# Attention tail and output projection: the PE order of the group-A PV products, and the split of the filler work

A Trainium2 kernel in Tile, reviewed for correctness before it was run.

## The reference

~~~python
import math
import jax, jax.numpy as jnp
from jax import lax
import numpy as np
D_MODEL = 1024
BATCH = 1
SEQ = 512
DEPTH = 1
PLE_DIM = 256
HEAD_DIM = 64
A_Q_HEADS = 8
A_KV_HEADS = 2
A_GROUP = A_Q_HEADS // A_KV_HEADS
A_WINDOW = 128
B_HEADS = 8
B_PATTERNS = ((128, 1), (512, 4), (2048, 16))
N_HEADS_TOTAL = A_Q_HEADS + B_HEADS
A_Q = A_Q_HEADS * HEAD_DIM
A_KV = A_KV_HEADS * HEAD_DIM
B_W = B_HEADS * HEAD_DIM
D_IN = A_Q + 2 * A_KV + 3 * B_W
D_MIX = A_Q + B_W
D_FF = 2816
NUM_BUCKETS = 32
MAX_DISTANCE = 2048
BLOCK = 128
EPS = 1e-6
NEG_INF = -1e30
kernel_name = "hymba_swa_sink_dilated_macaron_layer"
def rms_norm(x, g):
    xf = x.astype(jnp.float32)
    y = xf * lax.rsqrt(jnp.mean(xf * xf, axis=-1, keepdims=True) + EPS)
    return (y * g.astype(jnp.float32)).astype(x.dtype)
def swiglu(x, w_gu, w_down):
    g, u = jnp.split(x @ w_gu, 2, axis=-1)
    return (jax.nn.silu(g) * u) @ w_down
def t5_bucket(dist):
    max_exact = NUM_BUCKETS // 2
    n = jnp.maximum(dist, 0)
    nf = jnp.maximum(n, 1).astype(jnp.float32)
    large = max_exact + (jnp.log(nf / max_exact) / math.log(MAX_DISTANCE / max_exact)
                         * (NUM_BUCKETS - max_exact)).astype(jnp.int32)
    large = jnp.minimum(large, NUM_BUCKETS - 1)
    return jnp.where(n < max_exact, n, large)
def banded_attention(q, k, v, rel_bias, max_dist, stride):
    n, L, hkv, grp, dh = q.shape
    bq = math.gcd(L, BLOCK)
    nb = L // bq
    nk = bq + max_dist
    pad = ((0, 0), (max_dist, 0), (0, 0), (0, 0))
    k_pad = jnp.pad(k, pad)
    v_pad = jnp.pad(v, pad)
    key_idx = jnp.arange(nb)[:, None] * bq + jnp.arange(nk)[None, :]
    kb = k_pad[:, key_idx]
    vb = v_pad[:, key_idx]
    qb = q.reshape(n, nb, bq, hkv, grp, dh)
    logits = jnp.einsum('nbqhgd,nbkhd->nbhgqk', qb, kb,
                        preferred_element_type=jnp.float32) * (dh ** -0.5)
    rel = jnp.arange(bq)[:, None] + max_dist - jnp.arange(nk)[None, :]
    bias = rel_bias[t5_bucket(rel * stride)].astype(jnp.float32)
    bias = bias.reshape(bq, nk, hkv, grp).transpose(2, 3, 0, 1)
    in_band = (rel >= 0) & (rel <= max_dist)
    key_pos = key_idx - max_dist
    valid = in_band[None] & (key_pos >= 0)[:, None, :]
    logits = jnp.where(valid[None, :, None, None], logits + bias, NEG_INF)
    m = jnp.max(logits, axis=-1)
    pr = jnp.exp(logits - m[..., None])
    s = jnp.sum(pr, axis=-1)
    o = jnp.einsum('nbhgqk,nbkhd->nbqhgd', pr, vb.astype(jnp.float32))
    o = o.reshape(n, L, hkv, grp, dh)
    m = m.transpose(0, 1, 4, 2, 3).reshape(n, L, hkv, grp)
    s = s.transpose(0, 1, 4, 2, 3).reshape(n, L, hkv, grp)
    return o, m, s
def to_classes(t, r):
    b, s = t.shape[:2]
    rest = t.shape[2:]
    t = jnp.moveaxis(t.reshape((b, s // r, r) + rest), 2, 1)
    return t.reshape((b * r, s // r) + rest)
def from_classes(t, b, r):
    n, L = t.shape[:2]
    rest = t.shape[2:]
    t = jnp.moveaxis(t.reshape((b, r, L) + rest), 1, 2)
    return t.reshape((b, L * r) + rest)
def sink_swa_gqa(q_a, k_a, v_a, sinks, rel_bias_a):
    b, s, _ = q_a.shape
    q = q_a.reshape(b, s, A_KV_HEADS, A_GROUP, HEAD_DIM)
    k = k_a.reshape(b, s, A_KV_HEADS, HEAD_DIM)
    v = v_a.reshape(b, s, A_KV_HEADS, HEAD_DIM)
    o, m, den = banded_attention(q, k, v, rel_bias_a, A_WINDOW - 1, 1)
    sink = sinks.reshape(A_KV_HEADS, A_GROUP).astype(jnp.float32)
    m_all = jnp.maximum(m, sink)
    scale = jnp.exp(m - m_all)
    total = den * scale + jnp.exp(sink - m_all)
    o = o * (scale / total)[..., None]
    return o.reshape(b, s, A_Q)
def dilated_mixture(q_b, k_b, v_b, rel_bias_b):
    b, s, _ = q_b.shape
    q = q_b.reshape(b, s, B_HEADS, 1, HEAD_DIM)
    k = k_b.reshape(b, s, B_HEADS, HEAD_DIM)
    v = v_b.reshape(b, s, B_HEADS, HEAD_DIM)
    outs, maxes, dens = [], [], []
    for window, dil in B_PATTERNS:
        o, m, den = banded_attention(to_classes(q, dil), to_classes(k, dil), to_classes(v, dil),
                                     rel_bias_b, window // dil, dil)
        outs.append(from_classes(o, b, dil))
        maxes.append(from_classes(m, b, dil))
        dens.append(from_classes(den, b, dil))
    m_stack = jnp.stack(maxes)
    m_all = jnp.max(m_stack, axis=0)
    w = jnp.exp(m_stack - m_all)
    num = jnp.sum(w[..., None] * jnp.stack(outs), axis=0)
    den_all = jnp.sum(w * jnp.stack(dens), axis=0)
    return (num / den_all[..., None]).reshape(b, s, B_W)
def setup_inputs(seed: int = 0) -> dict:
    key = jax.random.key(seed)
    ks = jax.random.split(key, 24)
    f32 = jnp.float32
    def w(k, shape, fan_in):
        return jax.random.normal(k, shape, f32) * (fan_in ** -0.5)
    def gain(k, shape):
        return 1.0 + 0.05 * jax.random.normal(k, shape, f32)
    def small(k, shape, scale=0.02):
        return scale * jax.random.normal(k, shape, f32)
    D = D_MODEL
    return {
        "x": jax.random.normal(ks[0], (BATCH, SEQ, D), f32),
        "p": jax.random.normal(ks[1], (DEPTH, BATCH, SEQ, PLE_DIM), f32),
        "rel_bias": small(ks[2], (NUM_BUCKETS, N_HEADS_TOTAL), 0.5),
        "ffn1_pre_g": gain(ks[3], (DEPTH, D)),
        "ffn1_w_gu": w(ks[4], (DEPTH, D, 2 * D_FF), D),
        "ffn1_w_down": w(ks[5], (DEPTH, D_FF, D), D_FF),
        "ffn1_post_g": gain(ks[6], (DEPTH, D)),
        "attn_pre_g": gain(ks[7], (DEPTH, D)),
        "w_in": w(ks[8], (DEPTH, D, D_IN), D),
        "b_in": small(ks[9], (DEPTH, D_IN)),
        "sinks": small(ks[10], (DEPTH, A_Q_HEADS), 0.5),
        "w_out": w(ks[11], (DEPTH, D_MIX, D), D_MIX),
        "b_out": small(ks[12], (DEPTH, D)),
        "attn_post_g": gain(ks[13], (DEPTH, D)),
        "ffn2_pre_g": gain(ks[14], (DEPTH, D)),
        "ffn2_w_gu": w(ks[15], (DEPTH, D, 2 * D_FF), D),
        "ffn2_w_down": w(ks[16], (DEPTH, D_FF, D), D_FF),
        "ffn2_post_g": gain(ks[17], (DEPTH, D)),
        "ple_pre_g": gain(ks[18], (DEPTH, D)),
        "w_ple_gate": w(ks[19], (DEPTH, D, D), D),
        "w_ple_proj": w(ks[20], (DEPTH, PLE_DIM, D), PLE_DIM),
        "ple_post_g": gain(ks[21], (DEPTH, D)),
    }
def reference(x, p, rel_bias, ffn1_pre_g, ffn1_w_gu, ffn1_w_down, ffn1_post_g,
              attn_pre_g, w_in, b_in, sinks, w_out, b_out, attn_post_g,
              ffn2_pre_g, ffn2_w_gu, ffn2_w_down, ffn2_post_g,
              ple_pre_g, w_ple_gate, w_ple_proj, ple_post_g):
    h = x
    splits = [A_Q, A_Q + A_KV, A_Q + 2 * A_KV, A_Q + 2 * A_KV + B_W, A_Q + 2 * A_KV + 2 * B_W]
    for i in range(DEPTH):
        f = swiglu(rms_norm(h, ffn1_pre_g[i]), ffn1_w_gu[i], ffn1_w_down[i])
        h = h + 0.5 * rms_norm(f, ffn1_post_g[i])
        z = rms_norm(h, attn_pre_g[i]) @ w_in[i] + b_in[i]
        q_a, k_a, v_a, q_b, k_b, v_b = jnp.split(z, splits, axis=-1)
        out_a = sink_swa_gqa(q_a, k_a, v_a, sinks[i], rel_bias[:, :A_Q_HEADS])
        out_b = dilated_mixture(q_b, k_b, v_b, rel_bias[:, A_Q_HEADS:])
        mix = jnp.concatenate([out_a, out_b], axis=-1).astype(x.dtype)
        att = mix @ w_out[i] + b_out[i]
        h = h + rms_norm(att, attn_post_g[i])
        f = swiglu(rms_norm(h, ffn2_pre_g[i]), ffn2_w_gu[i], ffn2_w_down[i])
        h = h + 0.5 * rms_norm(f, ffn2_post_g[i])
        gate = jax.nn.sigmoid(rms_norm(h, ple_pre_g[i]) @ w_ple_gate[i])
        e = p[i] @ w_ple_proj[i]
        h = h + rms_norm(gate * e, ple_post_g[i])
    return h
_drawn_inputs = setup_inputs
def setup_inputs(seed=0):
    import zlib
    import numpy as np
    out = dict(_drawn_inputs(seed))
    spreads = {}
    factors = {'sinks': 8.0,
     'ffn2_pre_g': 2.912,
     'ffn2_post_g': 4.168,
     'ple_pre_g': 19.184,
     'ple_post_g': 3.035}
    for name, (base, spread) in spreads.items():
        noise = np.random.default_rng([zlib.crc32(name.encode()), seed]).standard_normal(out[name].shape)
        drawn = base * np.exp(spread * noise) if base else spread * noise
        out[name] = __import__('jax').numpy.asarray(drawn.astype(out[name].dtype))
    for name, factor in factors.items():
        out[name] = (out[name] * factor).astype(out[name].dtype)
    return out
~~~

## The kernel before

This version passed the check below.

Parts that the change does not touch are left out, as marked.

~~~python
import math
from contextlib import ExitStack
import numpy as np
import concourse.bass as bass
import concourse.tile as tile
from concourse import mybir
from concourse.masks import make_identity
from concourse._compat import with_exitstack
F32 = mybir.dt.float32
F32R = mybir.dt.float32r
AF = mybir.ActivationFunctionType
ALU = mybir.AluOpType
S, D, FF, DIN = 512, 1024, 2816, 2304
P, NT, NK, NFF = 128, 4, 8, 22
EPS = 1e-6
MASKED = -8e30
QA, KA, VA, QB, KB = 0, 4, 5, 6, 10
VB_COL = 1792
NPAIR, LAST = 11, 3
SUMS_AT = [3 + 3 * m // 2 for m in range(NPAIR)]
def _buckets(n):
    d = np.arange(n)
# ... lines 23 to 25 left out
def bias_constants():
    b = _buckets(512)
    out = []
    for n in (640, 384):
        pick = np.zeros((32, n), np.float32)
        add = np.full((8, n), MASKED, np.float32)
        for r in range(n):
            d = r - 127 if r < n - 1 else -1
            if n == 640:
                c = int(0 <= d <= 128) + int(d >= 0 and d % 4 == 0) + int(d >= 0 and d % 16 == 0)
            else:
                c = int(0 <= d <= 127)
# ... lines 38 to 43 left out
def hybrid_layer(ctx: ExitStack, tc: tile.TileContext, x, p, rel_bias, ffn1_pre_g, ffn1_w_gu, ffn1_w_down,
# ... lines 45 to 48 left out
    pool = ctx.enter_context(tc.tile_pool(name="sb", bufs=1))
    hpool = ctx.enter_context(tc.tile_pool(name="hp", bufs=1))
    psp = ctx.enter_context(tc.tile_pool(name="ps", bufs=1, space=bass.MemoryType.PSUM))
    ctx.enter_context(tc.manual_schedule(engines={mybir.EngineType.PE}))
    def sb(shape, dt, name):
        return pool.tile(shape, dt, name=name, tag=name)
    def dram(ap, offset, dims):
        return bass.AP(tensor=ap.tensor, offset=offset, ap=dims)
    PS = psp.tile([P, 8, 512], F32, name="banks", tag="banks")
    XH = sb([P, NK, 512], F32R, "xh")
    XL = sb([P, NK, 512], F32R, "xl")
    H1 = sb([P, NFF, 512], F32R, "hb")
    WR = sb([P, 8, 1024], F32R, "wr")
    RAW = sb([P, 4, 1024], F32, "raw")
    FB = sb([P, 6656], F32, "fb")
    BC = sb([P, 3, 1024], F32, "bc")
# ... lines 65 to 81 left out
    def lower(dt, name):
        cur["t"] = hpool.tile([P, NFF, 512], dt, name=name, tag="lower")
# ... lines 84 to 91 left out
    W = {}
# ... lines 93 to 144 left out
    def prep(key, slot):
        if key[0][0] in "abAceB" and len(key[0]) == 2 and key[0] != "vb":
            return operand(key, slot)
        hi, lo = slot
# ... lines 149 to 166 left out
    def pick(key):
        down = key[0][0] in "abcAeB" and key[0][1] in "12"
        second = down and key[0][0] in "acB"
        mine = free if down and not (second and key[1] >= NPAIR - LAST) else [a for a in free if not in_x(a)]
        if key[0] == "ple":
            mine = [a for a in free if in_x(a)]
        if second and NPAIR - LAST - 2 <= key[1] < NPAIR - LAST:
            mine = sorted(mine, key=lambda a: not in_x(a))
        if not mine:
# ... lines 176 to 179 left out
    def pump():
        while todo and free:
            slot = pick(todo[0])
            if slot is None:
# ... lines 184 to 272 left out
    def gu_half(ffn, ff, slot, cols, mid=None):
        ps = slot2(slot)
        for i, kind in enumerate("gu"):
            w = W[(kind + ffn, ff)]
            for k in range(NK):
                wstat(ps[:, i, cols], w, k, cols, k == 0, k == NK - 1)
            if i == 0 and cols.stop == 512:
                release(("g" + ffn, ff))
            if i == 0 and mid:
                mid()
    def gu_evac(ffn, ff, slot):
# ... lines 284 to 301 left out
    def pair_sums(n, m):
        raw, o = pair_raw(m), FB[:, 4096:6656]
        b11, b12, b21, b22 = (raw[:, i * 512:(i + 1) * 512] for i in range(4))
        for i, (x1, x2, op) in enumerate(((b11, b22, ALU.add), (b21, b11, ALU.subtract), (b12, b22, ALU.subtract),
                                          (b11, b12, ALU.add), (b21, b22, ALU.add))):
            nc.vector.tensor_tensor(o[:, i * 512:(i + 1) * 512], x1, x2, op=op)
# ... lines 308 to 311 left out
    HEAD_FF = 3
# ... lines 313 to 334 left out
    def e_tile(n, t):
        ps = slot2(t)
        for k in range(2):
            c = (2 * k + t) * P
            w = W[("ple", k)]
            for j, (a, b) in enumerate(((0, w[0]), (0, w[1]), (512, w[0]))):
                for i in range(2):
                    mm(ps[:, i, :], eslot[n][:, a + c:a + c + P], b[:, i * 512:(i + 1) * 512], k + j == 0, k + j == 3)
# ... lines 343 to 580 left out
    MH, ML = H0[:, 6:14, :], H1[:, 6:14, :]
    VAT = H0[:, 4:6, :].rearrange("p a (b g s c) -> p (a b) g s c", b=2, g=2, s=2)
# ... lines 583 to 607 left out
    OWN = [slice(0, 64), slice(64, 128)]
# ... lines 609 to 613 left out
        for j in range(2):
            nc.vector.scalar_tensor_tensor(q[OWN[1 - j], j, :], PS[OWN[j], bank, :], bfeat[OWN[j], f:f + 1],
                                           f32(q[OWN[j], j, :]), op0=ALU.add, op1=ALU.subtract)
    @sooner
    def k_evac(slot, f, bank):
        kh, kl = heads(slot[0]), heads(slot[1])
        for j in range(2):
            nc.scalar.activation(kh[OWN[j], j, :], PS[OWN[j], bank, :], AF.Identity, bias=bfeat[OWN[j], f:f + 1])
        for j in range(2):
            nc.vector.scalar_tensor_tensor(kl[OWN[j], j, :], PS[OWN[j], bank, :], bfeat[OWN[j], f:f + 1],
                                           f32(kh[OWN[j], j, :]), op0=ALU.add, op1=ALU.subtract)
        for kk in (kh, kl):
            for j in range(2):
                nc.sync.dma_start(f32(kk[OWN[1 - j], j, :]), f32(kk[OWN[j], j, :]))
    @sooner
    def va_evac(bank):
        raw = FB[:, 3072:3584]
        nc.scalar.activation(raw, PS[:, bank, :], AF.Identity, bias=bfeat[:, VA:VA + 1])
        return raw
    def va_transpose(raw, bank):
        for t in range(NT):
            nc.tensor.transpose(PS[:, bank, t * P:(t + 1) * P], raw[:, t * P:(t + 1) * P], ident)
        v = PS[:, bank, :].rearrange("p (t g c) -> p t g c", t=4, g=2)
        nc.scalar.copy(VAT[:, :, :, 0, :], v)
        nc.vector.tensor_tensor(VAT[:, :, :, 1, :], v, f32(VAT[:, :, :, 0, :]), op=ALU.subtract)
    OFFB = [0, 128, 384, 768]
    def back(a, c0, c1):
        v = a[:, c0:c1]
        return bass.AP(tensor=v.tensor, offset=v.offset + c1 - c0 - 1, ap=[v.ap[0], [-1, c1 - c0]])
    def stats(n):
        i = cnt.setdefault("st", 0)
        cnt["st"] += 1
        return small[:, 32 + (i % 8) * 4:32 + (i % 8) * 4 + n]
    def qk_b(s, j):
        q, kh, kl = heads(qslot[s % 2])[:, j, :], heads(kslot[s % 2][0])[:, j, :], heads(kslot[s % 2][1])[:, j, :]
        Pm = FB[:, j * 1280:(j + 1) * 1280]
        tb = tab(s)[:, j * 512:(j + 1) * 512]
        nm, rs = stats(4), stats(4)
        for i in range(NT):
            w = max(256, (i + 1) * P)
            o = (PS[:, 3, 0:256], PS[:, 3, 256:512], PS[:, 4, 0:384], PS[:, 5, :])[i]
            qi = q[:, i * P:(i + 1) * P]
            mm(o, qi, kh[:, :w], True, False)
            mm(o, qi, kl[:, :w], False, True)
        for i in range(NT):
            o = (PS[:, 3, 0:256], PS[:, 3, 256:512], PS[:, 4, 0:384], PS[:, 5, :])[i]
            n = (i + 1) * P
            pi = Pm[:, OFFB[i]:OFFB[i] + n]
            nc.vector.tensor_tensor_reduce(out=pi, in0=o[:, :n], in1=back(tb, 0, (i + 1) * P), scale=-0.125,
                                           scalar=3.0e38, op0=ALU.add, op1=ALU.min, accum_out=nm[:, i:i + 1])
            nc.scalar.activation(pi, pi, AF.Exp, bias=nm[:, i:i + 1], scale=-1.0, accum_out=rs[:, i:i + 1])
        nc.vector.reciprocal(rs, rs)
        for i in range(NT):
            pi = Pm[:, OFFB[i]:OFFB[i] + (i + 1) * P]
            nc.vector.tensor_scalar(pi, pi, rs[:, i:i + 1], None, op0=ALU.mult)
    def tr_b(s, j):
        Pm = FB[:, j * 1280:(j + 1) * 1280]
        def blk(i, kb):
            return Pm[:, OFFB[i] + kb * P:OFFB[i] + (kb + 1) * P]
        hi, lo = pt_b[(2 * s + j) % 3]
        for kb, bank, base in ((2, 2, -256), (0, 6, 0), (1, 7, -128), (3, 7, 0)):
            for i in range(kb, NT):
                c = base + i * P
                nc.tensor.transpose(PS[:, bank, c:c + P], blk(i, kb), ident)
        bh, bl = ptb2[0][:, (j % 2) * 256:(j % 2 + 1) * 256], ptb2[1][:, (j % 2) * 256:(j % 2 + 1) * 256]
        split(PS[:, 2, 0:256], bh, bl)
        split(flat(PS[:, 6:8, :]), hi, lo)
        return hi, lo, bh, bl
    def pv_b(s, j, pt):
        hi, lo, bh, bl = pt
        h = 2 * s + j
        o = PS[:, 2, :]
        parts = [(0, hi, 0, 512, 0), (1, hi, 512, 384, 128), (2, bh, 0, 256, 256), (3, hi, 896, 128, 384)]
        n = 0
        for kb, t, c, w, oc in parts:
            v = vtile(kb)[:, h, :, :].rearrange("p s c -> p (s c)")
            for src in ((hi, lo) if kb != 2 else (bh, bl)):
                mm(o[:, oc:oc + w], v, src[:, c:c + w], n == 0, n == 7)
                n += 1
        b_evac(s, j, o)
    @first
    def b_evac(s, j, o):
        tmp = FB[0:64, 3072 + j * 1024:3072 + j * 1024 + 512]
        raw = FB[j * 64:(j + 1) * 64, 2560:3072]
        nc.scalar.copy(tmp, o[64:128, :])
        nc.vector.tensor_tensor(raw, o[0:64, :], tmp, op=ALU.add)
        if j == 1:
            mix_split(s)
    @first
    def mix_split(s):
        raw = FB[:, 2560:3072]
        nc.scalar.copy(MH[:, s, :], raw)
        nc.vector.tensor_tensor(ML[:, s, :], raw, f32(MH[:, s, :]), op=ALU.subtract)
    @first
    def split(v, hi, lo):
        nc.scalar.copy(hi, v)
        nc.vector.tensor_tensor(lo, v, f32(hi), op=ALU.subtract)
    BLK = [(0, 0), (1, 0), (1, 1), (2, 1), (2, 2), (3, 2), (3, 3)]
    def qk_a(s, j):
        g = (s - 4) // 2
        h = 2 * (s - 4) + j
        q, kh, kl = heads(qslot[s % 2])[:, j, :], heads(kslot[0][0])[:, g, :], heads(kslot[0][1])[:, g, :]
        Pm = pa(s, j)
        tb = tab(s)[:, j * 256:(j + 1) * 256]
        nm, rs = stats(4), stats(4)
        es = stats(4)
        def sview(i):
            return PS[:, 4 + i // 2, (i % 2) * 256:(i % 2 + 1) * 256]
        for i in range(NT):
            k0 = max(0, i - 1) * P
            qi = q[:, i * P:(i + 1) * P]
            mm(sview(i), qi, kh[:, k0:k0 + 256], True, False)
            mm(sview(i), qi, kl[:, k0:k0 + 256], False, True)
        for i in range(NT):
            n = 128 if i == 0 else 256
            c = 0 if i == 0 else i * 256 - 128
            pi = Pm[:, c:c + n]
            nc.vector.tensor_tensor_reduce(out=pi, in0=sview(i)[:, :n], in1=back(tb, 0, n), scale=-0.125,
                                           scalar=nsink[:, h:h + 1], op0=ALU.add, op1=ALU.min,
                                           accum_out=nm[:, i:i + 1])
            nc.scalar.activation(pi, pi, AF.Exp, bias=nm[:, i:i + 1], scale=-1.0, accum_out=rs[:, i:i + 1])
        nc.scalar.activation(es, nm, AF.Exp, bias=psink[:, h:h + 1])
        nc.vector.tensor_tensor(rs, rs, es, op=ALU.add)
        nc.vector.reciprocal(rs, rs)
        for i in range(NT):
            n = 128 if i == 0 else 256
            c = 0 if i == 0 else i * 256 - 128
            pi = Pm[:, c:c + n]
            nc.vector.tensor_scalar(pi, pi, rs[:, i:i + 1], None, op0=ALU.mult)
    PTA = [ht(10), ht(8)]
    def tr_a(s, n):
        blks = range(0, 4) if n == 0 else range(4, 7)
        for b in blks:
            for j in range(2):
                c = (b - blks[0]) * 256 + j * P
                nc.tensor.transpose(PS[:, 6 + c // 512, c % 512:c % 512 + P], pa(s, j)[:, b * P:(b + 1) * P], ident)
        w = len(blks) * 256
        v = flat(PS[:, 6:8, :])[:, :w]
        hi, lo = PTA[n][0][:, :w], PTA[n][1][:, :w]
        split(v, hi, lo)
    def pv_a(s):
        g = (s - 4) // 2
        for n, (i, kb) in enumerate(BLK):
            o = PS[:, 2 + i // 2, (i % 2) * 256:(i % 2 + 1) * 256]
            v = VAT[:, kb, g, :, :].rearrange("p s c -> p (s c)")
            hi, lo = PTA[0] if n < 4 else PTA[1]
            c = (n % 4) * 256
            first = kb == max(0, i - 1)
            mm(o, v, hi[:, c:c + 256], first, False)
            mm(o, v, lo[:, c:c + 256], False, kb == i)
        a_evac(s, 2 if s == 7 else 1)
    @first
    def a_evac(s, parts):
        n = 4 // parts
        for q in range(parts):
            ov = flat(PS[:, 2:4, :])[:, q * n * 256:(q + 1) * n * 256]
            tmp = FB[0:64, 3072 + q * n * 256:3072 + (q + 1) * n * 256]
            cols = slice(q * n * P, (q + 1) * n * P)
            raw = FB[:, 2560:3072][:, cols]
            nc.scalar.copy(tmp, ov[64:128, :])
            for j in range(2):
                def pick(a):
                    return a.rearrange("p (i h c) -> p i h c", i=n, h=2)[:, :, j, :]
                nc.vector.tensor_tensor(raw[OWN[j], :].rearrange("p (i c) -> p i c", i=n), pick(ov[0:64, :]),
                                        pick(tmp), op=ALU.add)
            nc.scalar.copy(MH[:, s, cols], raw)
            nc.vector.tensor_tensor(ML[:, s, cols], raw, f32(MH[:, s, cols]), op=ALU.subtract)
    wslot = [0, 2, 3, 1]
    order = [(m, 4 + m) for m in range(4)] + [(m, m - 4) for m in range(4, 8)]
    def out_part(t, m, halves=(0, 1)):
        ps = slot2(wslot[t])
        cols = slice(t * P, (t + 1) * P)
        w = W[("o", order[m][1])]
        c = slice(halves[0] * 512, halves[-1] * 512 + 512)
        xstat([ps[:, i, :] for i in halves], MH[:, m, cols], ML[:, m, cols], w[0][:, c], w[1][:, c], m == 0, m == 7)
    def q_at(s, f):
        return lambda b: q_evac(s, f, b)
    def k_at(slot, f):
        return lambda b: k_evac(slot, f, b)
    def va_all(bank):
        raw = va_evac(bank)
        return lambda: va_transpose(raw, bank)
    units = []
    for s in range(4):
        units += [(KB + s, k_at(kslot[s % 2], KB + s)), (QB + s, q_at(s, QB + s))]
    units += [(KA, k_at(kslot[0], KA)), (0, q_at(4, 0)), (VA, va_all), (1, q_at(5, 1)), (2, q_at(6, 2)), (3, q_at(7, 3))]
    def filling():
        late = None
        for n, (f, ev) in enumerate(units):
            z_mm(f, n % 2, 0, 4)
            if late:
                late()
            yield
            z_mm(f, n % 2, 4, 8)
            late = ev(n % 2)
            yield
        for i in range(2):
            for m in range(4):
                out_part(0, m, (i,))
            yield
        for n, (t, m) in enumerate([(0, 4), (0, 5)] + [(1, m) for m in range(6)] + [(0, 6), (1, 6)]):
            out_part(t, m)
            if n % 2 and n != 7:
                yield
    fills = filling()
    def fill():
        next(fills, None)
    load_tab(0)
    load_tab(1)
    for _ in range(7):
        fill()
    heads_b = [(s, j) for s in range(4) for j in range(2)]
    pts = {}
    for n, (s, j) in enumerate(heads_b):
        qk_b(s, j)
        if j == 1 and s < 2:
            load_tab(s + 2)
        if n >= 2:
            pv_b(*heads_b[n - 2], pts.pop(n - 2))
        fill()
        if n >= 1:
            pts[n - 1] = tr_b(*heads_b[n - 1])
        fill()
    load_tab(4)
    for s in range(4, 8):
        qk_a(s, 0)
        if s == 4:
            pv_b(*heads_b[6], pts.pop(6))
        else:
            tr_a(s - 1, 0)
        fill()
        if s == 4:
            pts[7] = tr_b(*heads_b[7])
            load_tab(5)
        qk_a(s, 1)
        if s < 6:
            load_tab(s + 2)
        if s > 4:
            tr_a(s - 1, 1)
        fill()
        if s == 4:
            pv_b(*heads_b[7], pts.pop(7))
            prep(("o", 4), ht(0))
            prep(("o", 5), ht(1))
        else:
            pv_a(s - 1)
    o23 = [ht(7), ht(9)]
    for i, a in enumerate(o23):
        retire(a)
        prep(("o", 2 + i), a)
    b_o = bcast(2, b_out)
    tr_a(7, 0)
    fill()
    tr_a(7, 1)
    fill()
    pv_a(7)
    fill()
    state["lo"] = nc.vector
    todo.extend(gu_list("2") + down_list("2"))
    free.append((flat(H1[:, 16:18, :]), flat(H1[:, 20:22, :])))
    after.append((o23, (flat(H1[:, 14:16, :]), flat(H1[:, 18:20, :]))))
    pump()
    xss = {}
    def out_post(t):
        ps = flat(slot2(wslot[t]))
        a = buf("x")
        with tc.high_priority():
            nc.vector.tensor_tensor(a, ps, b_o, op=ALU.add)
        h = post(t, a, g_post, False, a, ps)
        store_h(t, h)
        xss[t] = pre(t, h, g_pre, a)
    for t in range(NT):
        for m in range(7 if t < 2 else 0, 8):
            out_part(t, m)
            if t == NT - 1 and m in (0, 3):
                transpose_x(m // 3, xss.pop(m // 3), wslot[m // 3])
            if t == NT - 1:
                f = order[m][1]
                if f not in (4, 5):
                    release(("o", f))
                else:
                    W.pop(("o", f))
        out_post(t)
    def tr_second(t):
        if t >= 2:
            transpose_x(t, xss.pop(t), 1)
    free.extend(half_slot(h1, j) for j in range(3))
    pump()
    lower(F32, "hidden2")
    ffn("2", tr_second, lambda: None)
    g_post = bcast(0, ffn2_post_g)
    g_pre = bcast(1, ple_pre_g)
    def last_extra():
        assert not todo
        lower(F32R, "gates")
        for k in range(5):
            prep(("gate", k), half_slot(flat(cur["t"]), k))
        todo.extend([("gate", k) for k in range(5, 8)])
    xss, xbuf = {}, {}
    def finish2(t):
        y = xbuf[t] = buf("x")
        h = post(t, flat(slot2(t)), g_post, True, y, y)
        store_h(t, h)
        xss[t] = pre(t, h, g_pre, y)
    down("2", last_extra, finish2, between_parts)
    g_ple = bcast(2, ple_post_g)
    ybuf = [xbuf[1], xbuf[1], xbuf[2], xbuf[3]]
    es = [RAW[:, i, :] for i in range(NT)]
    for t in range(NT):
        nc.sync.dma_start(es[t], ed[t * P:(t + 1) * P, :])
    for t in range(NT):
        ps = flat(slot2(t))
        cols = slice(t * P, (t + 1) * P)
        y, h = ybuf[t], load_h(t)
        last = t == NT - 1
        parts = [slice(0, 512), slice(512, 768), slice(768, 1024)] if last else [slice(0, 512), slice(512, 1024)]
        total = None
        for n, c in enumerate(parts):
            o = PS[:, 0, 0:256] if n == 2 else ps[:, c]
            for k in range(NK):
                wh, wl = W[("gate", k)]
                mm(o, XH[:, k, cols], wh[:, c], k == 0, False)
                mm(o, XH[:, k, cols], wl[:, c], False, False)
            if t < 3 and n == 0:
                transpose_x(t + 1, xss.pop(t + 1), t + 1)
            for k in range(NK):
                mm(o, XL[:, k, cols], W[("gate", k)][0][:, c], False, k == NK - 1)
            nc.scalar.activation(y[:, c], o, AF.Sigmoid)
            nc.vector.tensor_tensor(y[:, c], y[:, c], es[t][:, c], op=ALU.mult)
            ms = col()
            if last:
                nc.vector.tensor_tensor_reduce(out=o, in0=y[:, c], in1=y[:, c], scale=1.0 / D,
                                               scalar=EPS if n == 0 else total, op0=ALU.mult, op1=ALU.add,
                                               accum_out=ms)
            else:
                nc.scalar.activation(o, y[:, c], AF.Square, scale=1.0 / 32.0, accum_out=ms)
                nc.gpsimd.tensor_scalar(ms, ms, EPS if n == 0 else total, None, op0=ALU.add)
            nc.vector.tensor_tensor(y[:, c], y[:, c], g_ple[:, c], op=ALU.mult)
            total = ms
        r = col()
        nc.gpsimd.tensor_tensor(r, total, neghalf, op=ALU.pow)
        for c in (slice(0, 512), slice(512, 1024)):
            nc.vector.scalar_tensor_tensor(h[:, c], y[:, c], r, h[:, c], op0=ALU.mult, op1=ALU.add)
            nc.sync.dma_start(out[t * P:(t + 1) * P, c], h[:, c])
_INS = ['x', 'p', 'rel_bias', 'ffn1_pre_g', 'ffn1_w_gu', 'ffn1_w_down', 'ffn1_post_g', 'attn_pre_g', 'w_in', 'b_in',
        'sinks', 'w_out', 'b_out', 'attn_post_g', 'ffn2_pre_g', 'ffn2_w_gu', 'ffn2_w_down', 'ffn2_post_g',
        'ple_pre_g', 'w_ple_gate', 'w_ple_proj', 'ple_post_g']
def build(nc, shapes):
    args, arrays = [], {}
    for name, a in shapes:
        args.append(nc.dram_tensor(f"in_{name}_dram", a.shape, mybir.dt.from_np(a.dtype), kind="ExternalInput").ap())
        arrays[f"in_{name}_dram"] = a
    args.append(nc.dram_tensor("out_0_dram", (S, D), F32, kind="ExternalOutput").ap())
    with tile.TileContext(nc, schedule_with_timeline_sim=True) as tc:
        hybrid_layer(tc, *args)
    return arrays
def kernel(**inputs):
    import concourse.bacc as bacc
    from concourse.bass_utils import run_bass_kernel_spmd
    named = []
    for name in _INS:
        a = np.ascontiguousarray(inputs[name])
        if name == 'p':
            a = a.reshape(S, 256)
        elif name != 'rel_bias':
            a = a.reshape(a.shape[1:])
        named.append((name, np.ascontiguousarray(a)))
    named += list(zip(('pick_b', 'add_b', 'pick_a', 'add_a'), bias_constants()))
    nc = bacc.Bacc("TRN2", target_bir_lowering=False, num_devices=1)
    arrays = build(nc, named)
    r = run_bass_kernel_spmd(nc, [arrays], core_ids=[0])
    return r.results[0]["out_0_dram"].reshape(1, S, D)
~~~

## The change

The change gives the tensor engine more independent work while the softmax and the transpose evacuations of the group-A heads run. Each group-A PV product is delayed by one step: those of pairs 4 and 5 are issued after `qk_a(s, 0)` of the next trip, those of pairs 6 and 7 after one more `fill()`, so that the transposed probabilities have had time to be split. The projection filler is cut into six pieces instead of four, with extra `fill()` calls around the last transposes. The first three contributions of row tile 2 move into the last filler, so the final projection loop starts tile 2 at m = 3.

~~~diff
--- before.py
+++ after.py
@@ -810,12 +810,13 @@
         for i in range(2):
             for m in range(4):
                 out_part(0, m, (i,))
             yield
-        for n, (t, m) in enumerate([(0, 4), (0, 5)] + [(1, m) for m in range(6)] + [(0, 6), (1, 6)]):
-            out_part(t, m)
-            if n % 2 and n != 7:
-                yield
+        for parts in (((0, 4),), ((0, 5),), ((1, 0), (1, 1)), ((1, 2), (1, 3)), ((1, 4), (1, 5)),
+                      ((0, 6), (1, 6), (2, 0), (2, 1), (2, 2))):
+            for t, m in parts:
+                out_part(t, m)
+            yield
     fills = filling()
     def fill():
         next(fills, None)
     load_tab(0)
@@ -839,8 +840,10 @@
         qk_a(s, 0)
         if s == 4:
             pv_b(*heads_b[6], pts.pop(6))
         else:
+            if s > 5:
+                pv_a(s - 2)
             tr_a(s - 1, 0)
         fill()
         if s == 4:
             pts[7] = tr_b(*heads_b[7])
@@ -854,18 +857,19 @@
         if s == 4:
             pv_b(*heads_b[7], pts.pop(7))
             prep(("o", 4), ht(0))
             prep(("o", 5), ht(1))
-        else:
-            pv_a(s - 1)
     o23 = [ht(7), ht(9)]
     for i, a in enumerate(o23):
         retire(a)
         prep(("o", 2 + i), a)
     b_o = bcast(2, b_out)
+    fill()
+    pv_a(6)
     tr_a(7, 0)
     fill()
     tr_a(7, 1)
+    fill()
     fill()
     pv_a(7)
     fill()
     state["lo"] = nc.vector
@@ -882,9 +886,9 @@
         h = post(t, a, g_post, False, a, ps)
         store_h(t, h)
         xss[t] = pre(t, h, g_pre, a)
     for t in range(NT):
-        for m in range(7 if t < 2 else 0, 8):
+        for m in range((7, 7, 3, 0)[t], 8):
             out_part(t, m)
             if t == NT - 1 and m in (0, 3):
                 transpose_x(m // 3, xss.pop(m // 3), wslot[m // 3])
             if t == NT - 1:
~~~

## The check

The check is the build for the chip, then a run in the instruction-level simulator with its race detector on. The run must end, and the outputs must be finite and agree with the reference within bounds. The ways it can end:

A. it passes
B. a data race: two accesses to the same memory (SBUF, PSUM or DRAM) that nothing orders, a PSUM bank conflict among them
C. a semaphore race: a wait that different increments can meet, or an increment or clear that is not ordered with a wait and can change what the wait sees
D. deadlock or hang: instructions wait on each other for ever, whether the build finds the cycle, the simulator stops, or the run times out
E. NaN or inf turns up in an output or on the way
F. wrong values: finite, but they differ from the reference by more than the check allows
G. a read of memory that was never written or still holds another tile's data, or an access out of bounds
H. the build refuses the kernel: no space, an operand or instruction that the hardware rules do not allow, or a check of the builder such as low-precision accumulation
I. the chip stops the program with an error

## The review, before the run

PE runs in the written order, so the main risk is a use moved before its producer or after its buffer is overwritten. Tile orders the other engines from the recorded accesses.

**Filler count.** There are 14 units with two yields each (28), then two half-width yields (30), then six groups (36). The calls are 7 + 16 + 8 = 31 up to the end of the s loop. After it come one before `pv_a(6)`, one after `tr_a(7, 0)`, two after `tr_a(7, 1)` and one after `pv_a(7)`, which makes 36. No piece is dropped. Fills 1 to 30 keep their contents and places, so the q, k and VA evacuations are unchanged.

**PTA (written by `tr_a`, read by `pv_a`).** The order is now:
- s=5: tr(4,0), tr(4,1).
- s=6: pv(4), tr(5,0), tr(5,1).
- s=7: pv(5), tr(6,0), tr(6,1).
- after the loop: pv(6), tr(7,0), tr(7,1), pv(7).

Every `pv_a(s)` follows both of its transposes and precedes `tr_a(s+1, 0)`. The condition `s > 5` yields exactly 4 and 5, and the tail supplies 6 and 7.

**MH/ML.**
- Fill 31, second in s=7, runs (0,4); `a_evac(4)` was written in s=6.
- Fill 32 runs (0,5); `a_evac(5)` was written in s=7.
- Fill 35 runs (1,4) and (1,5), both ready.
- Fill 36 runs (0,6) and (1,6) after `pv_a(6)`; its (2,0..2) need only group B, finished in s=4.

**Weights.** m = 6 uses `("o", 2)`, prepared before the first tail fill. m = 0..2 use o4, o5 and o6, which fill 29 already used. They are released only under `t == NT - 1`.

**Coverage.** Tile 0 gets 0–3, 4, 5, 6, then 7. Tile 1 gets 0–6, then 7. Tile 2 gets 0–2, then 3–7. Tile 3 gets 0–7. `(7, 7, 3, 0)[t]` matches. Each tile accumulates in ascending m, so start falls on m = 0, stop on m = 7, and rounding is unchanged.

**PSUM banks**, taking `slot2(n)` as banks 2n and 2n+1:
- Banks 0–1: z units, then tile 0. The last unit is evacuated at fill 28, before fill 29 opens tile 0.
- Banks 4–5: `qk_a`, then tile 1. The last `qk_a(7, 1)` precedes fill 31; tile 1 opens at fill 33.
- Banks 6–7: `tr_a`, then tile 2. Tile 2 opens at fill 36, after `tr_a(7, 1)` and the split that `pv_a(7)` already needs. No visible code writes these banks before (2,3).
- Banks 2–3: the four `pv_a`, then tile 3.

The Trainium skill's PSUM page says a first matmul clears the written-bits of its whole bank in the quadrants it writes. The open groups of tiles 0, 1 and 2 lie in separate banks, so no start clears another's partial sum.

**FB scratch.** `a_evac(4)` now comes after `qk_a(6, 0)` has filled `pa(6, 0)`. The earlier version already ran `a_evac(5)` with both `pa(6, *)` live, and `a_evac(4)` with `pa(5, *)` live. The scratch at 2560:4096 therefore cannot overlap the live probabilities. The tables follow the same argument.

**Reused slots.** `prep(("o", 2 + i), a)` now precedes `pv_a(6)`, which reads only VAT and PTA. The earlier `pv_a(7)` followed the same prep with the same reads. The PTA rows join `free` only after `pv_a(7)` and fill 36.

**Deadlock and build.** No new tile, tag, shape or operand appears. The written order is a valid serial order, so the PE sequence closes no cycle.

The place that deserves the least trust is tile 2's partial sum, left open in banks 6–7 while `out_post(0)` and `out_post(1)` run. The bodies of `post` and `pre` are left out. Their arguments give them only the tile's own `ps` and the buffer `a` as scratch, so banks 6–7 should stay untouched.

Chances: A 92, B 2, C 1, D 1, E 0.5, F 2, G 1, H 0.4, I 0.1.

Forecast: A.

## The result

The version passed the check. It also gave the right result on a Trainium2 chip.

## An earlier try

An earlier version of this change gave wrong values:

~~~text
output 0 (1, 512, 1024): relative error 2.398e-01 (under 2e-2 is asked for); farthest at (0, 196, 285): 2.4522204399108887 for 18.596162796020508
~~~

From that version to this one:

~~~diff
--- before.py
+++ after.py
@@ -805,19 +805,19 @@
                 late()
             yield
             z_mm(f, n % 2, 4, 8)
             late = ev(n % 2)
             yield
         for i in range(2):
             for m in range(4):
                 out_part(0, m, (i,))
             yield
-        for parts in (((0, 4),), ((1, 0), (1, 1), (0, 5)), ((1, 2), (1, 3)), ((1, 4), (1, 5)),
+        for parts in (((0, 4),), ((0, 5),), ((1, 0), (1, 1)), ((1, 2), (1, 3)), ((1, 4), (1, 5)),
                       ((0, 6), (1, 6), (2, 0), (2, 1), (2, 2))):
             for t, m in parts:
                 out_part(t, m)
             yield
     fills = filling()
     def fill():
         next(fills, None)
     load_tab(0)
     load_tab(1)
@@ -841,18 +841,19 @@
         if s == 4:
             pv_b(*heads_b[6], pts.pop(6))
         else:
             if s > 5:
                 pv_a(s - 2)
             tr_a(s - 1, 0)
         fill()
         if s == 4:
             pts[7] = tr_b(*heads_b[7])
+            load_tab(5)
         qk_a(s, 1)
         if s < 6:
             load_tab(s + 2)
         if s > 4:
             tr_a(s - 1, 1)
         fill()
         if s == 4:
             pv_b(*heads_b[7], pts.pop(7))
             prep(("o", 4), ht(0))
~~~

## Which parts matter

Each of these was run through the same check:

- the change without its part at lines 843 to 843 (from `tr_a(s - 1, 0)`) of the kernel before: gave wrong values ("output 0 (1, 512, 1024): relative error 4.477e-01 (under 2e-2 is asked for); farthest at (0, 52, 317): -0.5395342111587524 for 18.275524139404297")
- the change without its part at lines 858 to 859 (from `else:`) of the kernel before: passed the check

## Why

**Every PV product must be present, and in its place.** The new order is tr(4,0), tr(4,1), pv(4), tr(5,0), tr(5,1), pv(5), tr(6,0), tr(6,1), pv(6), tr(7,0), tr(7,1), pv(7). The lines `if s > 5:` and `pv_a(s - 2)` supply pairs 4 and 5. The tail supplies 6 and 7.

The run without those two lines decides that they are needed. With the old `pv_a(s - 1)` also gone, pairs 4 and 5 get no `pv_a`, so `a_evac` never writes `MH[:, 4, :]`, `MH[:, 5, :]` or the matching ML. The projection still reads them. The result was finite wrong values, "relative error 4.477e-01". That fits older bytes of `H0` and `H1` in those rows. A missing write breaks no ordering, and these rows held older bytes of the same tiles, so only the comparison with the reference showed it.

**Deleting the old call is not needed for correct values.** With `pv_a(s - 1)` kept, pairs 4, 5 and 6 are each computed twice, and that run passed. Each repeat comes before the next pair's `tr_a(..., 0)`, so PTA still holds the same probabilities. `first = kb == max(0, i - 1)` starts each sum again, so the repeat writes the same MH and ML.

**The position before `tr_a(s - 1, 0)` matters.** `tr_a` splits into `PTA[n]`, which all pairs share. A `pv_a(s - 2)` placed after that call would read four blocks of pair s-1 and three of pair s-2. Those accesses would be ordered, so wrong values would be expected and no race (not run).

**Fillers against MH.** There are 28 + 2 + 6 = 36 pieces and 7 + 16 + 8 + 5 = 36 calls. Piece 31, holding (0,4), follows `a_evac(4)`. Piece 32, holding (0,5), follows `a_evac(5)`. Piece 36 holds (0,6) and (1,6), after `pv_a(6)`. Too few calls would drop a piece with no error at the call itself, because `next(fills, None)` is never checked at the end (not run).

**Tile 2 in banks 6 and 7.** `wslot[2]` is 3, the slot that `tr_a` also uses. Piece 36 is called after `pv_a(7)`, so the last transpose and its split are done. Opened before `tr_a(7, 1)`, the partial sum would on a chip be overwritten by the transposes (not run). The loop then resumes with `(7, 7, 3, 0)[t]`. The start flag is on m == 0 only, so m = 3 to 7 add to the open sum. A resume at 4 would lose one term (not run). A resume at 0 would on a chip start the sum again (not run).

**The earlier try.** It differs from this version in two places. It grouped (0,5) with (1,0) and (1,1), which gives 35 pieces for 36 calls, and the spare call does nothing. There (0,5) still followed `a_evac(5)`, and (2,0) to (2,2) still followed `tr_a(7, 1)`. By that count the grouping is legal.

It also lacked `load_tab(5)`. The calls then load 0 to 4, 6 and 7. `qk_a(5, j)` reads `tab(5)`, which without its load would hold older bytes instead of pair 5's table. Wrong biases for pair 5 would give finite wrong values, which is the kind of failure reported.

**What is not settled.** The two edits came together, so no run isolates `load_tab(5)`. That older bytes stand there is inferred from the order of the calls. The filler split and the new start for tile 2 were not run alone, and no timing is shown.

## On a chip

The printed result says this version also gave the right result on a Trainium2 chip, so the question is closed for that run. In general a simulator pass leaves real engine timing open: the Trainium skill's PSUM page says two engines on one bank and quadrant at once raise an error and can return wrong data, and here the order between engines on banks 6 and 7 rests on the waits that Tile emits.

## The review in hindsight

The forecast was right. The deciding step was the written-out PTA sequence with its conclusion, "Every `pv_a(s)` follows both of its transposes and precedes `tr_a(s+1, 0)`", together with the count of 36 pieces against 36 calls. The run without the inserted call confirms that the calls for 4 and 5, which the review said the condition yields, are needed.

There is one real gap. The bias tables were closed with "The tables follow the same argument", which concerns overlap with scratch only. The review never listed the loads. They are 0 and 1 up front, 2 and 3 in the group-B loop, 4 before the group-A loop, then 5, 6 and 7 inside it, each before its `qk`. The change leaves those lines alone, so nothing was missed here, but a missing `load_tab(5)` is the likely fault of the earlier try.

The place named as least trusted, tile 2's open sum, held.

## What to carry to other kernels

When work is moved between loop trips, list each call by its index and check that every index occurs at least once, after its producer and before its buffer is written again. Do this for table loads as well as for matmuls. A dropped call can pass the build and the race detector and show up only as finite wrong values, as the run without the inserted `pv_a` did. A call repeated on unchanged inputs, with a fresh start flag, can be harmless, as the other run shows.
